# A change to a kernel

A Trainium2 kernel in raw Bass. Each change is traced through the code before it is run; then its result is given, and at the end why.

## The inputs

From the reference program:

~~~python
D_MODEL = 1024
BATCH = 1
SEQ = 512
DEPTH = 1
PLE_DIM = 256
A_HEADS = 8
A_HEAD_DIM = 64
A_WIDTH = A_HEADS * A_HEAD_DIM
DILATED_PATTERNS = ((128, 1), (512, 4), (2048, 16))
ATT_BLOCK = 128
B_HEADS = 4
B_HEAD_DIM = 128
B_WIDTH = B_HEADS * B_HEAD_DIM
CONV_WIDTH = 4
DELTA_CHUNK = 64
MIX_WIDTH = A_WIDTH + B_WIDTH
IN_SIZES = (A_WIDTH, A_WIDTH, A_WIDTH, B_WIDTH, B_WIDTH, B_WIDTH, B_WIDTH, B_HEADS, B_HEADS)
IN_COLS = sum(IN_SIZES)
N_EXPERTS = 32
TOP_K = 4
D_EXPERT = D_MODEL
SWIGLU_LIMIT = 7.0
SWIGLU_ALPHA = 1.702
MOE_BLOCK = 128
LN_EPS = 1e-5
RMS_EPS = 1e-6
L2_EPS = 1e-6
DEEPNORM_ALPHA = (2.0 * DEPTH) ** 0.25
DEEPNORM_BETA = (8.0 * DEPTH) ** -0.25
kernel_name = "hymba_dilated_deltanet_moe_deepnorm"
~~~

The reference program's inputs, by name, type and shape:

~~~text
x: float32 [1, 512, 1024]
p: float32 [1, 1, 512, 256]
w_in: float32 [1, 1024, 3592]
conv_w: float32 [1, 4, 1536]
a_log: float32 [1, 4]
dt_bias: float32 [1, 4]
gnorm_w: float32 [1, 128]
w_out: float32 [1, 1024, 1024]
ln1_g: float32 [1, 1024]
ln1_b: float32 [1, 1024]
w_router: float32 [1, 1024, 32]
b_router: float32 [1, 32]
w_gate_up: float32 [1, 32, 1024, 2048]
b_gate_up: float32 [1, 32, 2048]
w_down: float32 [1, 32, 1024, 1024]
b_down: float32 [1, 32, 1024]
w_ple_gate: float32 [1, 1024, 1024]
b_ple_gate: float32 [1, 1024]
w_ple_proj: float32 [1, 256, 1024]
ln2_g: float32 [1, 1024]
ln2_b: float32 [1, 1024]
~~~

## The kernel

This version passes the check below. Parts that the changes do not touch are left out, as marked.

~~~python
import math
from contextlib import ExitStack
import numpy as np
import concourse.bass as bass
from concourse import mybir
F32 = mybir.dt.float32
F32R = mybir.dt.float32r
BF16 = mybir.dt.bfloat16
I32 = mybir.dt.int32
U32 = mybir.dt.uint32
ALU = mybir.AluOpType
ACT = mybir.ActivationFunctionType
AX = mybir.AxisListType
P = 128
SEQ = 512
D = 1024
NT = SEQ // P
KD = D // P
# ... lines 19 to 21 left out
NE = 32
TOPK = 4
FE = 1024
KF = FE // P
TW = 2 * FE
BLOCK_TILES = KD + KF // 2
# ... lines 28 to 33 left out
BLK = KD * 512
# ... lines 35 to 63 left out
    return c
def table_rows():
    t = np.zeros((P, NE * CAP // P * 4), np.int32)
    t[:, 0::4] = SKIP
    t[:, 1::4] = SKIP
    return t
def payload():
    t = np.zeros((P, NT, TOPK, 4), np.int32)
    for tt in range(NT):
        tok = tt * P + np.arange(P)
        t[:, tt, :, 0] = tok[:, None]
        t[:, tt, :, 1] = tok[:, None] * TOPK + np.arange(TOPK)
    return t.reshape(P, NT * TOPK * 4)
def hybrid_layer(nc, x, xT, pT, w_in, conv_w, a_log, dt_bias, gnorm_w, w_out, ln1_g, ln1_b,
                 w_router, b_router, w_gate_up, b_gate_up, w_down, b_down,
                 w_ple_gate, b_ple_gate, w_ple_proj, ln2_g, ln2_b, consts, table0, pay0, out):
    ctx = ExitStack()
    with ctx:
        def sb(name, shape, dt=F32):
            return ctx.enter_context(nc.sbuf_tensor(name, shape, dt))
        def sem(name):
            return ctx.enter_context(nc.semaphore(name))
        x1_rows = nc.dram_tensor("x1_rows", (SEQ, D), F32, kind="Internal").ap()
        x1_cols = nc.dram_tensor("x1_cols", (P, KD, SEQ), F32, kind="Internal").ap()
        y_rows = nc.dram_tensor("y_rows", (SEQ * TOPK, D), F32, kind="Internal").ap()
        table = nc.dram_tensor("dispatch_table", (NE * CAP, 4), I32, kind="Internal").ap()
        bias_parts = nc.dram_tensor("bias_parts", (NE, 3, 2 * FE), BF16, kind="Internal").ap()
        with nc.sbuf_tensor("W", [P, 3 * FE * KD], F32) as W:
            pass
        WR = sb("WR", [P, 3 * FE * KD], F32R)
        def w_in_view(ring, s):
            return ring[:, s * BLK:(s + 1) * BLK].rearrange("p (k n) -> p k n", k=KD)
        w_in_raw = [w_in_view(W, s) for s in range(SLOTS)]
        w_in_lo = [w_in_view(WR, s) for s in range(SLOTS)]
        w_in_hi = [w_in_view(WR, SLOTS + s) for s in range(2)]
        XTH = w_in_view(WR, SLOTS + 2)
        gu_tile = [W[:, k * 2 * FE:(k + 1) * 2 * FE] for k in range(KD)]
        dn_tile = [W[:, (2 * KD + k) * FE:(2 * KD + k + 1) * FE] for k in range(KF)]
        LT = W[:, 0:2048].rearrange("p (h n) -> p h n", h=HB)
        KB = W[:, 2048:4096].rearrange("p (h n) -> p h n", h=HB)
        KDEC = W[:, 4096:6144].rearrange("p (h n) -> p h n", h=HB)
        VB = W[:, 6144:8192].rearrange("p (h n) -> p h n", h=HB)
        AT = W[:, 8192:10240].rearrange("p (h n) -> p h n", h=HB)
# ... lines 107 to 114 stand in the diff
        S2 = sb("S2", [P, 3, SEQ])
        with ExitStack() as front:
            def sf(name, shape):
                return front.enter_context(nc.sbuf_tensor(name, shape, F32))
            with nc.sbuf_tensor("XA", [P, KD, SEQ], F32) as XA:
                pass
            XTL = front.enter_context(nc.sbuf_tensor("XTL", [P, KD, SEQ], F32R))
            MXA = sf("MXA", [P, 4, SEQ])
            PT = sf("PT", [P, 4, SEQ])
            DT = sf("DT", [P, 12, SEQ])
            VT = sf("VT", [P, NT, SEQ])
        w_hi = sb("w_hi", [P, 2, TW], F32R)
        w_lo = sb("w_lo", [P, 2, TW], F32R)
        xh, xl, ah, al = (sb(n, [P, KD, P], F32R) for n in ("xh", "xl", "ah", "al"))
        ET = sb("ET", [P, 4, FE])
        g_t, u_t, s_t, y_t = (ET[:, j, :] for j in range(4))
        MXB = XA[:, 0:4, :]
        ST = [XA[:, 4, :], XA[:, 5, :]]
        VN = XA[:, 6, :]
        YT = XA[:, 7, :]
        X1T = DT[:, 4:12, :]
# ... lines 136 to 144 stand in the diff
        ones = C[:, C_ONES:C_ONES + P]
        upper = C[:, C_UPPER:C_UPPER + P]
        negm = C[:, C_NEGM:C_NEGM + P]
        strict = C[:, C_STRICT:C_STRICT + P]
        w_ba = sb("w_ba", [P, KD, 2 * HB])
        w_ba_hi, w_ba_lo = (sb(n, [P, KD, 2 * HB], F32R) for n in ("w_ba_hi", "w_ba_lo"))
        cw = sb("cw", [P, 12, 4])
        na = sb("na", [P, HB])
        dtb = sb("dtb", [P, HB])
        nw = sb("nw", [P, P])
        w_rt = sb("w_rt", [P, KD, NE])
        b_rt = sb("b_rt", [NE, 1])
        logitT = DT[0:NE, 1, :]
        b_dn = XA[0:NE, 6:8, :].rearrange("p a n -> p (a n)")
        b_pg = (VT[0:1, 2, :], S2[0:1, 2, :])
        small = sb("small", [P, 512])
        cols = [small[:, j * 16:(j + 1) * 16] for j in range(32)]
        BA = small[:, 0:32]
        BAT = S2[0:2 * HB, 2, :]
        BETA, GG, GC, GL, EGC, EGL, EKD, BKE, XX, E1, SP1 = cols[2:13]
        nmax, den, rden = (small[:, 208 + 32 * j:240 + 32 * j] for j in range(3))
        MS, RSD = cols[19], cols[20]
        stat = small[:, 336:336 + 12]
        mv = small[:, 348:350]
        std = small[:, 350:354]
        rstd = small[:, 354:358]
        shift_by = small[:, 358:362]
        junk = sb("junk", [P, P])
        eps_l2, eps_rms, eps_ln, one_c = (sb(n, [P, 1]) for n in ("eps_l2", "eps_rms", "eps_ln", "one_c"))
        s_ple = (XA[:, 4:6, :], ET[:, 1, :].rearrange("p (a n) -> p a n", a=2))
        logit = sb("logit", [P, NT, NE])
        topv = sb("topv", [P, NT, 8])
        topi = sb("topi", [P, NT, 8], U32)
        topf = sb("topf", [P, NT, TOPK])
        gate = sb("gate", [P, NT, TOPK])
        gsum = sb("gsum", [P, NT, 1])
        memb = sb("memb", [P, NT, NE])
        onehot = S2[:, 2, :].rearrange("p (n e) -> p n e", e=NE)
        work = DT[:, 1, :].rearrange("p (n e) -> p n e", e=NE)
        rowf = sb("rowf", [P, NT * TOPK])
        rowi = sb("rowi", [P, NT * TOPK], U32)
        gmat = sb("gmat", [P, NT, NE])
# ... lines 187 to 201 left out
        ld_x0 = [sem(f"ld_x0_{q}") for q in range(4)]
        ld_w = [sem(f"ld_w{j}") for j in range(SLOTS)]
        def w_in_loads(blk):
            return 16 * (blk // SLOTS + (1 if blk % SLOTS else 0))
        ld_wout, ld_x, ld_ln, ld_ple = (sem(n) for n in ("ld_wout", "ld_x", "ld_ln", "ld_ple"))
        PLE_LOADS = (16 * 4, 16 * 8)
        st_bias, st_table, st_x1, ld_slots = (sem(n) for n in ("st_bias", "st_table", "st_x1", "ld_slots"))
        ld_gu = [sem(f"ld_gu{k}") for k in range(KD)]
        ld_dn = [sem(f"ld_dn{q}") for q in range(KF // 2)]
        ld_bias, ld_xslot, st_out = (sem(n) for n in ("ld_bias", "ld_xslot", "st_out"))
        ld_y = [[sem(f"ld_y{t}_{pair}") for pair in range(2)] for t in range(NT)]
        (split_done, x_hi, x_lo, wi_hi, wi_lo, proj_done, evac_done, conv_done, ba_split, ba_mm, ba_rows, ba_done, silu_done,
         sc_mm, sc_read, sc_exp, sc_max, p_norm, tr_mm, tr_evac, o_mm, o_evac,
         sq_done, nrm_mm, nrm_ln, nrm_rs, nrm_done, gates_f, gc_mm, gsc_done,
         dp_bc, dp_arg, dp_kb, dp_e, dp_dec, dp_decs, dp_la, dp_lt, dp_tr, dp_kdec, dp_kbvb, dp_qdec,
         dt_ready, dt_mm, dd_ready, inv_a, inv_t1, inv_b, w_mm, w_evac,
         st_zero, scan_v, scan_vn, scan_s, scan_st, scan_o, sq_sum, rms_done, y_norm, y_gated, yt_mm, mix_ready,
         mix_mm, mix_read, ln_mv, ln_std, x1_ready, xt_mm, xt_evac,
         rt_t, rt_biased, rt_mm, rt_memb, pos_mm, route_exp, route_e, gm_ready, gT_mm, gT_evac, extra_ready,
         ple_gmm, ple_mm, ple_sig, ple_read, rows_ready, tab_done,
         dch, ach) = (sem(n) for n in (
            "split_done x_hi x_lo wi_hi wi_lo proj_done evac_done conv_done ba_split ba_mm ba_rows ba_done silu_done "
            "sc_mm sc_read sc_exp sc_max p_norm tr_mm tr_evac o_mm o_evac "
            "sq_done nrm_mm nrm_ln nrm_rs nrm_done gates_f gc_mm gsc_done "
            "dp_bc dp_arg dp_kb dp_e dp_dec dp_decs dp_la dp_lt dp_tr dp_kdec dp_kbvb dp_qdec "
            "dt_ready dt_mm dd_ready inv_a inv_t1 inv_b w_mm w_evac "
            "st_zero scan_v scan_vn scan_s scan_st scan_o sq_sum rms_done y_norm y_gated yt_mm mix_ready "
            "mix_mm mix_read ln_mv ln_std x1_ready xt_mm xt_evac "
            "rt_t rt_biased rt_mm rt_memb pos_mm route_exp route_e gm_ready gT_mm gT_evac extra_ready "
            "ple_gmm ple_mm ple_sig ple_read rows_ready tab_done dch ach").split())
        (xg_zero, gathered, xgt_mm, xh_ready, xl_ready, hi_ready, lo_ready, hi_used, w_used, h_read, g_ready, sig_ready, m_ready,
         act_ready, at_mm, ah_ready, al_ready, y_evac, y_sent, dg_ready, gi_ready,
         fin_pair, fin_rstd, fin_scaled, fin_times, fin_done, pool_steps) = (sem(n) for n in (
            "xg_zero gathered xgt_mm xh_ready xl_ready hi_ready lo_ready hi_used w_used h_read g_ready sig_ready m_ready "
            "act_ready at_mm ah_ready al_ready y_evac y_sent dg_ready gi_ready "
            "fin_pair fin_rstd fin_scaled fin_times fin_done pool_steps").split())
        block = ctx.enter_context(nc.Block())
        w_in_k = w_in[0].rearrange("(k p) n -> p k n", p=P)
        w_out_k = w_out[0].rearrange("(k p) n -> p k n", p=P)
        w_pg_k = w_ple_gate[0].rearrange("(k p) n -> p k n", p=P)
        w_pj_k = w_ple_proj[0].rearrange("(k p) n -> p k n", p=P)
        gu_d = w_gate_up[0].rearrange("e (k p) n -> e k p n", p=P)
# ... lines 244 to 249 stand in the diff
            return i * BLOCK_TILES + KD + BLOCK_TILES - KF // 2
        DN_LAST = NE * BLOCK_TILES - KF // 2
        def extra_at(j):
            return j * BLOCK_TILES + NE * BLOCK_TILES
        QUARTERS = [slice(q, q + KD // 4) for q in range(0, KD, KD // 4)]
        HALVES = [slice(q, q + KD // 2) for q in range(0, KD, KD // 2)]
        def split_steps(blk):
            return 2 * (blk + 1) if blk else 0
        def bank_free(eng, g):
            if g >= 2:
                f = g - 2
                if f < 12:
                    eng.wait_ge(evac_done, f + 1)
                elif f < 24:
                    eng.wait_ge(conv_done, f - 11)
                else:
                    eng.wait_ge(evac_done, f - 11)
        @block.sync
        def _(sp):
            for part, loaded in zip(QUARTERS, ld_x0):
                sp.dma_start(XA[:, part, :], xT[:, part, :]).then_inc(loaded, 16)
                sp.dma_start(w_in_raw[0][:, part, :], w_in_k[:, part, 0:512]).then_inc(loaded, 16)
            sp.dma_start(w_in_raw[1], w_in_k[:, :, 512:1024]).then_inc(ld_w[1], 16)
            sp.dma_start(C[:, :], consts).then_inc(ld_c, 16)
            sp.dma_start(DT[0:NE, 0:4, :].rearrange("p a n -> p (a n)"), b_gate_up[0]).then_inc(ld_bgu, 16)
            sp.dma_start(w_in_raw[2], w_in_k[:, :, 1024:1536]).then_inc(ld_w[2], 16)
            sp.dma_start(w_ba[:, :, :], w_in_k[:, :, 3584:3592]).then_inc(ld_small, 16)
            sp.dma_start(cw[:, :, :], conv_w).then_inc(ld_small, 16)
            sp.dma_start(na[:, :], a_log.partition_broadcast(P)).then_inc(ld_small, 16)
            sp.dma_start(dtb[:, :], dt_bias.partition_broadcast(P)).then_inc(ld_small, 16)
            sp.dma_start(nw[:, :], gnorm_w.partition_broadcast(P)).then_inc(ld_small, 16)
            sp.dma_start(w_rt[:, :, :], w_router[0].rearrange("(k p) n -> p k n", p=P)).then_inc(ld_small, 16)
            sp.dma_start(b_rt[:, :], b_router.rearrange("o n -> n o")).then_inc(ld_small, 16)
            sp.dma_start(pay[:, :, :].rearrange("p n w -> p (n w)"), pay0).then_inc(ld_small, 16)
            sp.dma_start(table.rearrange("(p r) w -> p (r w)", p=P), table0).then_inc(st_table, 16)
            sp.wait_ge(split_done, 3)
            parts = DT[0:NE, 8:12, :].rearrange("p a n -> p (a n)").bitcast(BF16)
            sp.dma_start(bias_parts[:, 0, :], parts[:, 0:2 * FE]).then_inc(st_bias, 16)
            sp.dma_start(bias_parts[:, 1, :], parts[:, 2 * FE:4 * FE]).then_inc(st_bias, 16)
            low = DT[0:NE, 4:6, :].rearrange("p a n -> p (a n)").bitcast(BF16)
            sp.dma_start(bias_parts[:, 2, :], low[:, 0:2 * FE]).then_inc(st_bias, 16)
            for j in range(SLOTS, NBLK):
# ... lines 292 to 295 left out
            sp.dma_start(W[:, 16384:24576].rearrange("p (k n) -> p k n", k=KD), w_out_k).then_inc(ld_wout, 16)
# ... lines 297 to 302 left out
            sp.dma_start(LN[:, 0, :], ln1_g.partition_broadcast(P)).then_inc(ld_ln, 16)
            sp.dma_start(LN[:, 1, :], ln1_b.partition_broadcast(P)).then_inc(ld_ln, 16)
            sp.dma_start(S2[:, 0:2, :], pT).then_inc(ld_ple, 16)
            sp.dma_start(b_pg[0], b_ple_gate[:, 0:512]).then_inc(ld_ple, 16)
            sp.wait_ge(scan_o, NT)
            sp.dma_start(PG[0], w_pg_k[:, :, 0:512]).then_inc(ld_ple, 16)
            for k in range(6):
                sp.dma_start(gu_tile[k], gu_d[0, k]).then_inc(ld_gu[k], 16)
            sp.wait_ge(st_bias, 48)
            sp.dma_start(bias_t, bias_parts[0]).then_inc(ld_bias, 16)
            sp.wait_ge(x1_ready, 1)
            sp.dma_start(x1_rows[0:P, :], X1[:, 0, :]).then_inc(st_x1, 16)
            sp.wait_ge(mix_mm, NT)
            for q in range(KF // 2):
                sp.dma_start(dn_pair[q], dn_d[0, q]).then_inc(ld_dn[q], 16)
            sp.wait_ge(scan_vn, NT)
            sp.wait_ge(yt_mm, NT)
            sp.dma_start(b_dn, b_down[0]).then_inc(ld_wout, 16)
            for t in range(1, NT):
                sp.wait_ge(x1_ready, t + 1)
                sp.dma_start(x1_rows[t * P:(t + 1) * P, :], X1[:, t, :]).then_inc(st_x1, 16)
            sp.wait_ge(xt_evac, 2 * NT)
            sp.dma_start(x1_cols, X1T).then_inc(st_x1, 16)
            sp.wait_ge(tab_done, 16 * NT * TOPK)
            sp.dma_start(slots[:, :, :], table.rearrange("(e c) w -> c e w", c=CAP)[0:P]).then_inc(ld_slots, 16)
            sp.wait_ge(ple_mm, NT)
            for k in (6, 7):
                sp.dma_start(gu_tile[k], gu_d[0, k]).then_inc(ld_gu[k], 16)
            sp.dma_start(PJ[1], w_pj_k[:, :, 512:1024]).then_inc(ld_ple, 16)
            sp.dma_start(b_pg[1], b_ple_gate[:, 512:1024]).then_inc(ld_ple, 16)
            def load_gate_up(e, before):
                for k in range(KD):
                    sp.wait_ge(lo_ready, before + k + 1)
                    sp.dma_start(gu_tile[k], gu_d[e, k]).then_inc(ld_gu[k], 16)
                    if k == 2:
                        sp.wait_ge(w_used, before + 1)
                        sp.dma_start(bias_t, bias_parts[e]).then_inc(ld_bias, 16)
            def load_down(e, before):
                for q in range(KF // 2):
                    sp.wait_ge(lo_ready, before + q + 1)
                    sp.dma_start(dn_pair[q], dn_d[e, q]).then_inc(ld_dn[q], 16)
            load_gate_up(1, 0)
            load_gate_up(2, gu_at(1))
            load_down(1, dn_at(0))
# ... lines 347 to 356 stand in the diff
                    sp.wait_ge(y_sent, (j + NE) * 16)
# ... lines 358 to 368 stand in the diff
                for k in range(TOPK):
# ... lines 370 to 375 stand in the diff
                else:
                    sp.wait_ge(x1_ready, NT + 1)
                sp.dma_start(out[t * P:(t + 1) * P, :], X1[:, t, :]).then_inc(st_out, 16)
            sp.wait_ge(st_out, 16 * NT)
        @block.tensor
        def _(pe):
            mm, tr = nc.tensor.matmul, nc.tensor.transpose
            def project(g):
                blk, j = divmod(g, 4)
                bank_free(pe, g)
                js = slice(j * P, (j + 1) * P)
                for n, ks in enumerate(QUARTERS if blk == 0 else HALVES):
                    if g == 0:
                        pe.wait_ge(x_lo, n + 1)
                    if j == 0:
                        pe.wait_ge(wi_lo, split_steps(blk) + n + 1)
                    for k in range(ks.start, ks.stop):
                        for x, w in ((XTH, w_in_hi[blk % 2]), (XTL, w_in_hi[blk % 2]), (XTH, w_in_lo[blk % SLOTS])):
                            ends = dict(start=(k == 0 and x is XTH and w is w_in_hi[blk % 2]),
                                        stop=(k == KD - 1 and w is w_in_lo[blk % SLOTS]))
                            if blk in (2, 6):
                                last = mm(bank[g % 2], x[:, k, js], w[:, k, :], **ends)
                            else:
                                last = mm(bank[g % 2], w[:, k, js], x[:, k, :], **ends)
                last.then_inc(proj_done, 1)
            def scores(n):
                h, i = divmod(n, NT)
                r0, c = (h % 2) * EA, h // 2
                if n >= 2:
                    pe.wait_ge(sc_read, n - 1)
                mm(bank[2 + n % 2][:, 0:(i + 1) * P], QK[r0:r0 + EA, c, i * P:(i + 1) * P],
                   QK[r0:r0 + EA, 4 + c, 0:(i + 1) * P], start=True, stop=True).then_inc(sc_mm, 1)
            def transpose_probs(n):
                i = n % NT
                pe.wait_ge(p_norm, n + 1)
                if n >= 2:
                    pe.wait_ge(tr_evac, n - 1)
                for kt in range(i + 1):
                    last = tr(bank[4 + n % 2][:, kt * P:(kt + 1) * P], S2[:, n % 3, kt * P:(kt + 1) * P], ident)
                last.then_inc(tr_mm, 1)
            def attend(h):
                r0 = (h % 2) * EA
                pe.wait_ge(tr_evac, NT * (h + 1))
# ... lines 419 to 608 left out
            def ple_gate(n):
                half, t = divmod(n, NT)
                if t == 0:
                    pe.wait_ge(ld_ple, PLE_LOADS[half])
                if n == 0:
                    pe.wait_ge(y_norm, NT)
                    pe.wait_ge(xt_evac, 2)
                if n >= 2:
                    pe.wait_ge(ple_sig, n - 1)
                for k in range(KD):
                    mm(bank[2 + n % 2], (X1T, X1C)[half][:, k, t * P:(t + 1) * P], PG[half][:, k, :],
                       start=(k == 0), stop=False)
                mm(bank[2 + n % 2], ones[0:1, :], b_pg[half], start=False, stop=True).then_inc(ple_gmm, 1)
# ... lines 622 to 636 left out
            ple_gate(0)
# ... lines 638 to 646 left out
            def ple_rest(n):
                half, t = divmod(n, NT)
                s = slice(t * P, (t + 1) * P)
                if n == 0:
                    pe.wait_ge(gT_evac, 1)
                    pe.wait_ge(ld_wout, 32)
                if half == 0:
                    if n:
                        pe.wait_ge(ple_read, n)
                    for q in range(2):
                        mm(bank[6 + q], gT[:, s], b_dn[:, q * 512:(q + 1) * 512], start=True, stop=True)
                elif n >= 2:
                    pe.wait_ge(ple_read, n - 1)
                b = bank[PROJ_BANK[half] + n % 2]
                mm(b, S2[:, 0, s], PJ[half][:, 0, :], start=True, stop=False)
                mm(b, S2[:, 1, s], PJ[half][:, 1, :], start=False, stop=True).then_inc(ple_mm, 1)
# ... lines 663 to 680 left out
            def gate_up(i, at):
# ... lines 682 to 687 left out
                for k in range(KD):
                    pe.wait_ge(hi_ready, at + k + 1)
# ... lines 690 to 694 left out
                    pe.wait_ge(lo_ready, at + k + 1)
# ... lines 696 to 699 left out
            def down(i, at):
                pe.wait_ge(al_ready, i + 1)
                pe.wait_ge(y_evac, i + 1)
                for q in range(KF // 2):
                    pe.wait_ge(hi_ready, at + q + 1)
# ... lines 705 to 712 left out
                    pe.wait_ge(lo_ready, at + q + 1)
                    for j in range(2):
                        k = 2 * q + j
                        for n in range(2):
                            last = mm(bank[4 + n], ah[:, k, :], w_lo[:, q % 2, j * FE + n * 512:j * FE + (n + 1) * 512],
                                      start=False, stop=(k == KF - 1))
                    last.then_inc(w_used, 1)
            def rows_in(i):
                pe.wait_ge(gathered, i * 16 + 16)
                if not isinstance(i, int) or i >= 2:
                    pe.wait_ge(al_ready, i - 1)
                transpose_rows(i, xg, xgt_mm)
            def acts(i, rows):
                pe.wait_ge(act_ready, i + 1)
                pe.wait_ge(xl_ready, rows)
                transpose_rows(i, g_t, at_mm)
            ple_gate(1)
            ple_rest(0)
            for t in range(2, NT):
                ple_gate(t)
                ple_rest(t - 1)
            pe.wait_ge(gathered, 16)
            pe.wait_ge(extra_ready, 1)
            transpose_rows(0, xg, xgt_mm, first_bank=0)
            ple_rest(NT - 1)
            pe.wait_ge(ple_sig, NT)
            gate_up(0, gu_at(0))
            pe.wait_ge(ple_read, NT)
            rows_in(1)
            gate_up(1, gu_at(1))
            acts(0, 2)
            rows_in(2)
            down(0, dn_at(0))
            acts(1, 3)
            with pe.Fori(2, NE - 1) as i:
                gate_up(i, gu_at(i))
                rows_in(i + 1)
                down(i - 1, dn_at(i - 1))
                acts(i, i + 2)
            gate_up(NE - 1, gu_at(NE - 1))
            down(NE - 2, dn_at(NE - 2))
            acts(NE - 1, NE)
            down(NE - 1, DN_LAST)
            pe.wait_ge(extra_ready, 1)
            n_extra = pe.value_load(extra_i[0:1, 32:33], min_val=0, max_val=15)
            with pe.If(n_extra > 0):
                with pe.Fori(0, n_extra) as j:
                    pe.wait_ge(al_ready, j + NE)
                    rows_in(j + NE)
# ... lines 762 to 772 stand in the diff
            chain = [0]
            def link(ins):
                chain[0] += 1
                ins.then_inc(ach, 1)
                act.wait_ge(ach, chain[0])
            def w_in_upper(blk):
                for n, ks in enumerate(QUARTERS if blk == 0 else HALVES):
                    if blk == 0:
                        act.wait_ge(ld_x0[n], 32)
                        A(XTH[:, ks, :], XA[:, ks, :], ACT.Copy).then_inc(x_hi, 1)
                    else:
                        act.wait_ge(ld_w[blk % SLOTS], w_in_loads(blk))
                    if blk >= 2:
                        act.wait_ge(proj_done, 4 * (blk - 1))
                    A(w_in_hi[blk % 2][:, ks, :], w_in_raw[blk % SLOTS][:, ks, :], ACT.Copy).then_inc(wi_hi, 1)
            w_in_upper(0)
            w_in_upper(1)
            act.wait_ge(ld_small, 128)
            act.wait_ge(dch, 1)
            A(w_ba_hi[:, :, :], w_ba[:, :, :], ACT.Copy).then_inc(ba_split, 1)
            link(A(na[:, :], na[:, :], ACT.Exp))
            link(nc.scalar.mul(na[:, :], na[:, :], -1.0))
            for g in range(12):
                if g in (4, 8):
                    w_in_upper(g // 4 + 1)
                act.wait_ge(proj_done, g + 1)
                blk, j = divmod(g, 4)
                dst = (QK[:, j, :], QK[:, 4 + j, :], VT[:, j, :])[blk]
                A(dst, bank[g % 2], ACT.Copy).then_inc(evac_done, 1)
            def exps(n):
                i = n % NT
                act.wait_ge(sc_max, n + 1)
                s = S2[:, n % 3, 0:(i + 1) * P]
                A(s, s, ACT.Exp, bias=nmax[:, n:n + 1], accum_out=den[:, n:n + 1]).then_inc(sc_exp, 1)
            def evac_probs(n):
                h, i = divmod(n, NT)
                act.wait_ge(tr_mm, n + 1)
                if h:
                    act.wait_ge(o_mm, h)
                A(PT[:, 0:i + 1, i * P:(i + 1) * P],
                  bank[4 + n % 2][:, 0:(i + 1) * P].rearrange("p (k n) -> p k n", n=P), ACT.Copy).then_inc(tr_evac, 1)
            def evac_out(h):
                r0 = (h % 2) * EA
# ... lines 816 to 936 left out
            x1_evac(2)
            deviation(3)
            x1_evac(3)
            act.wait_ge(route_e, 3)
            A(gate[:, :, :], gate[:, :, :], ACT.Exp).then_inc(route_exp, 1)
            act.wait_ge(gT_mm, 1)
            A(gT, bank[0][0:NE, :], ACT.Copy).then_inc(gT_evac, 1)
            def ple_sigmoid(n):
                act.wait_ge(ple_gmm, n + 1)
                if n >= 2:
                    act.wait_ge(ple_read, n - 1)
                A(s_ple[n // NT][:, n % 2, :], bank[2 + n % 2], ACT.Sigmoid).then_inc(ple_sig, 1)
            for t in range(NT):
                ple_sigmoid(t)
                if t == NT - 1:
                    act.wait_ge(xgt_mm, 1)
                    A(xh[:, :, :], PS[:, 0:2, :].rearrange("p b n -> p (b n)").rearrange("p (k n) -> p k n", k=KD),
                      ACT.Copy).then_inc(xh_ready, 1)
                if t == 1:
                    act.wait_ge(ld_gu[0], 16)
                    A(w_hi[:, 0, :], gu_tile[0], ACT.Copy).then_inc(hi_ready, 1)
            six_seven = PS[:, 6:8, :].rearrange("p b n -> p (b n)").rearrange("p (k n) -> p k n", k=KD)
            def rows_out(i):
                act.wait_ge(xgt_mm, i + 1)
                A(xh[:, :, :], six_seven, ACT.Copy).then_inc(xh_ready, 1)
            def sigmoid(i):
                act.wait_ge(g_ready, i + 1)
                A(s_t, g_t, ACT.Sigmoid, scale=1.702).then_inc(sig_ready, 1)
            def acts_out(i):
                act.wait_ge(at_mm, i + 1)
                A(ah[:, :, :], six_seven, ACT.Copy).then_inc(ah_ready, 1)
            def y_out(i, at):
                act.wait_ge(w_used, at + KF // 2)
                act.wait_ge(dg_ready, i + 1)
                A(y_t, PS[:, 4:6, :].rearrange("p b n -> p (b n)"), ACT.Copy,
                  scale=d_idx[:, 1:2].bitcast(F32)).then_inc(y_evac, 1)
            def hi_parts(i, raws, loads, at, first, last):
                for k in range(first, last):
                    act.wait_ge(loads[k], i * 16 + 16)
                    if not isinstance(at, int) or at + k >= 2:
                        act.wait_ge(hi_used, at + k - 1)
                        act.wait_ge(lo_ready, at + k - 1)
# ... lines 979 to 986 stand in the diff
            hi_gu(0, gu_at(0), 1, KD)
            rows_out(1)
            sigmoid(0)
            def turn(i, rows=True, first=False):
                hi_gu(i, gu_at(i), 0, 2)
                if first:
                    hi_gu(i, gu_at(i), 2, KD)
                    acts_out(i - 1)
                else:
                    y_out(i - 2, dn_at(i - 2))
                    acts_out(i - 1)
                    hi_gu(i, gu_at(i), 2, KD)
                hi_dn(i - 1, dn_at(i - 1), 0, 2)
                if rows:
                    rows_out(i + 1)
                sigmoid(i)
                hi_dn(i - 1, dn_at(i - 1), 2, 4)
            turn(1, first=True)
# ... lines 1005 to 1014 stand in the diff
            with act.If(n_extra > 0):
                with act.Fori(0, n_extra) as j:
                    rows_out(j + NE)
                    hi_gu(j + NE, extra_at(j), 0, KD)
                    sigmoid(j + NE)
                    acts_out(j + NE)
                    hi_dn(j + NE, extra_at(j) + KD, 0, 4)
                    y_out(j + NE, extra_at(j) + KD)
            for t in range(NT):
                ple_sigmoid(NT + t)
                deviation(t, norm=1)
                if t < NT - 1:
                    act.wait_ge(fin_rstd, t + 1)
                    A(X1[:, t, :], X1[:, t, :], ACT.Identity, scale=rstd[:, t:t + 1],
                      bias=shift_by[:, t:t + 1]).then_inc(fin_scaled, 1)
        @block.vector
        def _(dve):
            V = nc.vector
            chain = [0]
            def link(ins):
                chain[0] += 1
                ins.then_inc(dch, 1)
                dve.wait_ge(dch, chain[0])
            V.memset(eps_l2[:, :], L2_EPS)
            V.memset(eps_rms[:, :], RMS_EPS)
            V.memset(eps_ln[:, :], LN_EPS)
            V.memset(one_c[:, :], 1.0)
            link(V.memset(ones3[:, :], 1.0))
            def w_in_lower(blk):
                for n, ks in enumerate(QUARTERS if blk == 0 else HALVES):
                    if blk == 0:
                        dve.wait_ge(x_hi, n + 1)
                        V.tensor_tensor(XTL[:, ks, :], XA[:, ks, :], XTH[:, ks, :].bitcast(F32),
                                        ALU.subtract).then_inc(x_lo, 1)
                    dve.wait_ge(wi_hi, split_steps(blk) + n + 1)
                    V.tensor_tensor(w_in_lo[blk % SLOTS][:, ks, :], w_in_raw[blk % SLOTS][:, ks, :],
                                    w_in_hi[blk % 2][:, ks, :].bitcast(F32), ALU.subtract).then_inc(wi_lo, 1)
            w_in_lower(0)
            w_in_lower(1)
            dve.wait_ge(ba_split, 1)
            V.tensor_tensor(w_ba_lo[:, :, :], w_ba[:, :, :], w_ba_hi[:, :, :].bitcast(F32),
                            ALU.subtract).then_inc(ba_split, 1)
            dve.wait_ge(ld_bgu, 16)
            b32 = DT[0:NE, 0:4, :].rearrange("p a n -> p (a n)")
            rest = DT[0:NE, 4:8, :].rearrange("p a n -> p (a n)")
            parts = DT[0:NE, 8:12, :].rearrange("p a n -> p (a n)").bitcast(BF16)
            hi, mid = parts[:, 0:2 * FE], parts[:, 2 * FE:4 * FE]
            low = DT[0:NE, 4:6, :].rearrange("p a n -> p (a n)").bitcast(BF16)
            link(V.tensor_copy(hi, b32))
            link(V.tensor_tensor(rest, b32, hi, ALU.subtract))
            link(V.tensor_copy(mid, rest))
            link(V.tensor_tensor(b32, rest, mid, ALU.subtract))
            V.tensor_copy(low, b32).then_inc(split_done, 3)
# ... lines 1068 to 1240 left out
            def residual(c):
# ... lines 1242 to 1247 left out
                if c == 0:
                    dve.wait_ge(ld_ln, 32)
# ... lines 1250 to 1328 left out
            for t in range(NT):
# ... lines 1330 to 1339 left out
                if t == 1:
                    dve.wait_ge(hi_ready, 1)
                    V.tensor_tensor(w_lo[:, 0, :], gu_tile[0], w_hi[:, 0, :].bitcast(F32),
                                    ALU.subtract).then_inc(lo_ready, 1)
            six_seven = PS[:, 6:8, :].rearrange("p b n -> p (b n)").rearrange("p (k n) -> p k n", k=KD)
            def lo_parts(raws, at, first, last):
                for k in range(first, last):
                    dve.wait_ge(hi_ready, at + k + 1)
                    if not isinstance(at, int) or at + k >= 2:
                        dve.wait_ge(w_used, at + k - 1)
                    V.tensor_tensor(w_lo[:, k % 2, :], raws[k], w_hi[:, k % 2, :].bitcast(F32),
                                    ALU.subtract).then_inc(lo_ready, 1)
            def clamp(i, at):
                dve.wait_ge(w_used, at + KD)
                if not isinstance(i, int) or i:
                    dve.wait_ge(at_mm, i)
                V.tensor_scalar(g_t, PS[:, 0:2, :].rearrange("p b n -> p (b n)"), 7.0, None,
                                ALU.min).then_inc(g_ready, 1)
                V.tensor_scalar(u_t, PS[:, 2:4, :].rearrange("p b n -> p (b n)"), 7.0, -7.0,
                                ALU.min, ALU.max).then_inc(h_read, 1)
                dve.wait_ge(sig_ready, i + 1)
                V.tensor_tensor(s_t, g_t, s_t, ALU.mult).then_inc(m_ready, 1)
            def swiglu(i):
                dve.wait_ge(h_read, i + 1)
                dve.wait_ge(m_ready, i + 1)
                V.scalar_tensor_tensor(g_t, u_t, 1.0, s_t, ALU.add, ALU.mult).then_inc(act_ready, 1)
            def rows_rest(i):
                dve.wait_ge(xh_ready, i + 1)
                V.tensor_tensor(xl[:, :, :], six_seven, xh[:, :, :].bitcast(F32), ALU.subtract).then_inc(xl_ready, 1)
            def acts_rest(i):
                dve.wait_ge(ah_ready, i + 1)
                V.tensor_tensor(al[:, :, :], six_seven, ah[:, :, :].bitcast(F32), ALU.subtract).then_inc(al_ready, 1)
            dve.wait_ge(ple_read, NT)
            lo_parts(gu_tile, gu_at(0), 1, KD)
            rows_rest(1)
            clamp(0, gu_at(0))
            swiglu(0)
            def turn(i, rows=True, first=False):
                lo_parts(gu_tile, gu_at(i), 0, 2)
                if first:
                    lo_parts(gu_tile, gu_at(i), 2, KD)
                    acts_rest(i - 1)
                else:
                    acts_rest(i - 1)
                    lo_parts(gu_tile, gu_at(i), 2, KD)
                lo_parts(dn_raw, dn_at(i - 1), 0, 2)
                clamp(i, gu_at(i))
                lo_parts(dn_raw, dn_at(i - 1), 2, 3)
                swiglu(i)
                if rows:
                    rows_rest(i + 1)
                lo_parts(dn_raw, dn_at(i - 1), 3, 4)
            turn(1, first=True)
# ... lines 1393 to 1401 stand in the diff
                with dve.Fori(0, n_extra) as j:
                    rows_rest(j + NE)
                    lo_parts(gu_tile, extra_at(j), 0, KD)
                    clamp(j + NE, extra_at(j))
                    swiglu(j + NE)
                    acts_rest(j + NE)
                    lo_parts(dn_raw, extra_at(j) + KD, 0, 4)
            def add_ple(t):
                ple_product(NT + t)
                half = X1[:, t, 512:1024]
                V.tensor_tensor(half, half, s_ple[1][:, t % 2, :], ALU.add).then_inc(ple_read, 1)
                dve.wait_ge(ple_read, NT + t + 1)
            add_ple(0)
            for t in range(NT):
                row = X1[:, t, :]
                dve.wait_ge(ld_y[t][1], 32)
                for k in (2, 3):
                    link(V.tensor_tensor(row, row, y_in(t, k), ALU.add))
                dve.wait_ge(fin_pair, t + 1)
                link(V.tensor_tensor(row, row, y_in(t, 0), ALU.add))
                if t:
                    add_ple(t)
                if t < NT - 1:
                    moments(t, norm=1)
                    dve.wait_ge(ln_std, NT + t + 1)
                    link(V.reciprocal(rstd[:, t:t + 1], std[:, t:t + 1]))
                    V.scalar_tensor_tensor(shift_by[:, t:t + 1], mv[:, 0:1], -1.0, rstd[:, t:t + 1], ALU.mult,
                                           ALU.mult).then_inc(fin_rstd, 1)
                else:
                    dve.wait_ge(ld_ln, 64)
                    centre(t, LN2[:, 0, :], norm=1)
                    divide_shift(t, LN2[:, 1, :], x1_ready, norm=1)
        @block.gpsimd
        def _(pool):
            G = nc.gpsimd
            pool.wait_ge(proj_done, 24)
            pool.wait_ge(silu_done, 2)
            for n in range(8):
                G.tensor_tensor(SQ[:, n, :], DT[:, n, :], DT[:, n, :], ALU.mult).then_inc(sq_done, 1)
            pool.wait_ge(proj_done, 28)
            G.memset(ST[0], 0.0).then_inc(st_zero, 1)
            pool.wait_ge(ld_c, 16)
# ... lines 1444 to 1511 left out
            n_extra = pool.value_load(extra_i[0:1, 32:33], min_val=0, max_val=15)
            with pool.If(n_extra > 0):
                with pool.Fori(0, n_extra) as j:
# ... lines 1515 to 1524 left out
            def shift(t):
                pool.wait_ge(fin_scaled, t + 1)
                G.tensor_tensor(X1[:, t, :], X1[:, t, :], LN2[:, 0, :], ALU.mult).then_inc(fin_times, 1)
                pool.wait_ge(fin_times, t + 1)
                G.tensor_tensor(X1[:, t, :], X1[:, t, :], LN2[:, 1, :], ALU.add).then_inc(fin_done, 1)
            pool.wait_ge(ld_ln, 64)
# ... lines 1531 to 1537 left out
def kernel(**inputs):
# ... lines 1539 to 1543 left out
    arrays = {
# ... lines 1545 to 1554 left out
        "ln2_g": a["ln2_g"].reshape(D), "ln2_b": a["ln2_b"].reshape(D),
# ... lines 1556 to 1565 left out
~~~

## The check

Each version is built for the chip and then run in the instruction-level simulator with its race detector on. The run must end, and the outputs must be finite and agree with the reference within bounds. A version can fail by a data race, a semaphore race, a deadlock, NaN or inf, wrong values, a read of memory that it has not written, or a refusal by the build. The simulator fills memory that was never written with NaN and refuses most reads of bytes that still belong to an earlier tile. The race detector takes semaphore waits and drains, with what follows from them, as order. Queue order serves between TensorE's matmuls and transposes, except in the row-tile case below; on another engine it does not order a compute instruction's write after an earlier compute instruction's read, whatever the distance. It also counts as data races, when nothing orders them, two engines on one PSUM bank and 32-partition quadrant, reads included; two matmuls from different row tiles of one tiling mode into one bank and quadrant; and two Pool instructions in which different Q7 cores both read or both write the same 16 partitions, the cores being counted from each operand's start partition. A wait on an engine's compute instruction covers its earlier compute instructions. Most reads of SBUF or PSUM bytes last written under another tensor's name are refused, padding included.

## Change 1, to the kernel above

~~~diff
--- before.py
+++ after.py
@@ -107,8 +107,8 @@
         T1 = W[:, 10240:12288].rearrange("p (h n) -> p h n", h=HB)
         SQ = W[:, (SLOTS + 1) * BLK:(SLOTS + 2) * BLK].rearrange("p (n c) -> p n c", n=8)
         DD = W[:, 12288:16384].rearrange("p (h c s n) -> p h c s n", h=HB, c=NT, s=2)
-        PG = [W[:, o:o + BLK].rearrange("p (k n) -> p k n", k=KD) for o in (6 * TW, 2 * TW)]
-        X1C = W[:, 0:BLK].rearrange("p (k n) -> p k n", k=KD)
+        PG = [W[:, o:o + BLK].rearrange("p (k n) -> p k n", k=KD) for o in (6 * TW, 6 * TW)]
+        X1C = W[:, 4 * TW:6 * TW].rearrange("p (k n) -> p k n", k=KD)
         QK = sb("QK", [P, KD, SEQ])
         X1 = QK[:, :, :].rearrange("p k n -> p (k n)").rearrange("p (t n) -> p t n", t=NT)
         ZT = sb("ZT", [P, NT, SEQ])
@@ -136,9 +136,9 @@
         xg = ZT[:, 0:2, :].rearrange("p a n -> p (a n)")
         PJ = (VT[:, 0:2, :], ZT[:, 2:4, :])
         LN = PT[:, :, :].rearrange("p a n -> p (a n)").rearrange("p (k n) -> p k n", k=2)
-        LN2 = W[:, 4 * TW:5 * TW].rearrange("p (k n) -> p k n", k=2)
+        LN2 = W[:, 8 * TW:9 * TW].rearrange("p (k n) -> p k n", k=2)
         def y_in(t, k):
-            tile = ((6, 7), (9, 10), (5, 8), (11, 6))[t][k // 2]
+            tile = ((0, 1), (2, 3), (9, 10), (11, 0))[t][k // 2]
             return W[:, tile * TW + (k % 2) * D:tile * TW + (k % 2 + 1) * D]
         C = sb("C", [P, C_TOTAL])
         ident = C[:, C_IDENT:C_IDENT + P]
@@ -244,6 +244,7 @@
         dn_d = w_down[0].rearrange("e (q j p) n -> e q p j n", p=P, j=2)
         dn_raw = [W[:, (KD + q) * TW:(KD + q + 1) * TW] for q in range(KF // 2)]
         dn_pair = [t.rearrange("p (j n) -> p j n", j=2) for t in dn_raw]
+        dn_last = gu_tile[0:KF // 2]
         def gu_at(i):
             return 0 if isinstance(i, int) and i == 0 else i * BLOCK_TILES - KF // 2
         def dn_at(i):
@@ -347,10 +348,13 @@
             with sp.Fori(2, NE - 1) as i:
                 load_gate_up(i + 1, gu_at(i))
                 load_down(i, dn_at(i - 1))
-            load_down(NE - 1, dn_at(NE - 2))
+            for q in range(KF // 2):
+                sp.wait_ge(lo_ready, gu_at(NE - 1) + q + 1)
+                sp.dma_start(dn_last[q].rearrange("p (j n) -> p j n", j=2), dn_d[NE - 1, q]).then_inc(ld_dn[q], 16)
             sp.wait_ge(extra_ready, 1)
             n_extra = sp.value_load(extra_i[0:1, 32:33], min_val=0, max_val=15)
             with sp.If(n_extra > 0):
+                sp.wait_ge(lo_ready, NE * BLOCK_TILES)
                 with sp.Fori(0, n_extra) as j:
                     e = sp.value_load(extra_i[0:1, bass.ds(j, 1)], min_val=0, max_val=NE - 1)
                     row = sp.value_load(extra_i[0:1, bass.ds(j + 16, 1)], min_val=0, max_val=NE * CAP - P)
@@ -358,11 +362,9 @@
                     sp.dma_start(xslot[:, :], table[bass.ds(row, P), :]).then_inc(ld_xslot, 16)
                     load_gate_up(e, extra_at(j - 1))
                     load_down(e, extra_at(j - 1) + KD)
-            sp.wait_ge(lo_ready, extra_at(n_extra - 1) + 5)
+            sp.wait_ge(lo_ready, extra_at(n_extra - 1) + KD)
             sp.dma_start(X1C, x1_cols).then_inc(ld_ple, 16)
             sp.dma_start(PG[1], w_pg_k[:, :, 512:1024]).then_inc(ld_ple, 16)
-            sp.dma_start(LN2[:, 0, :], ln2_g.partition_broadcast(P)).then_inc(ld_ln, 16)
-            sp.dma_start(LN2[:, 1, :], ln2_b.partition_broadcast(P)).then_inc(ld_ln, 16)
             sp.wait_ge(y_sent, (n_extra + NE) * 16)
             for t in range(NT):
                 rows = y_rows[t * P * TOPK:(t + 1) * P * TOPK, :].rearrange("(p k) n -> p k n", k=TOPK)
@@ -370,6 +372,9 @@
                     if (t, k) == (3, 2):
                         sp.wait_ge(ln_mv, NT + 1)
                     sp.dma_start(y_in(t, k), rows[:, k, :]).then_inc(ld_y[t][k // 2], 16)
+                if t == 0:
+                    sp.dma_start(LN2[:, 0, :], ln2_g.partition_broadcast(P)).then_inc(ld_ln, 16)
+                    sp.dma_start(LN2[:, 1, :], ln2_b.partition_broadcast(P)).then_inc(ld_ln, 16)
             for t in range(NT):
                 if t < NT - 1:
                     sp.wait_ge(fin_done, t + 1)
@@ -762,11 +767,9 @@
                     gate_up(j + NE, extra_at(j))
                     acts(j + NE, j + NE + 1)
                     down(j + NE, extra_at(j) + KD)
-            ple_gate(NT)
-            for t in range(1, NT):
+            for t in range(NT):
                 ple_gate(NT + t)
-                ple_rest(NT + t - 1)
-            ple_rest(2 * NT - 1)
+                ple_rest(NT + t)
         @block.scalar
         def _(act):
             A = nc.scalar.activation
@@ -979,8 +982,8 @@
                     A(w_hi[:, k % 2, :], raws[k], ACT.Copy).then_inc(hi_ready, 1)
             def hi_gu(i, at, first, last):
                 hi_parts(i, gu_tile, ld_gu, at, first, last)
-            def hi_dn(i, at, first, last):
-                hi_parts(i, dn_raw, ld_dn, at, first, last)
+            def hi_dn(i, at, first, last, raws=dn_raw):
+                hi_parts(i, raws, ld_dn, at, first, last)
             act.wait_ge(ple_read, NT)
             act.wait_ge(st_x1, 16 * (NT + 1))
             A(junk[:, 0:1], one_c[:, :], ACT.Copy).then_inc(y_evac, 1)
@@ -1005,10 +1008,10 @@
             with act.Fori(2, NE - 1) as i:
                 turn(i)
             turn(NE - 1, rows=False)
-            hi_dn(NE - 1, DN_LAST, 0, 2)
+            hi_dn(NE - 1, DN_LAST, 0, 2, dn_last)
             y_out(NE - 2, dn_at(NE - 2))
             acts_out(NE - 1)
-            hi_dn(NE - 1, DN_LAST, 2, 4)
+            hi_dn(NE - 1, DN_LAST, 2, 4, dn_last)
             y_out(NE - 1, DN_LAST)
             act.wait_ge(extra_ready, 1)
             n_extra = act.value_load(extra_i[0:1, 32:33], min_val=0, max_val=15)
@@ -1393,9 +1396,9 @@
             with dve.Fori(2, NE - 1) as i:
                 turn(i)
             turn(NE - 1, rows=False)
-            lo_parts(dn_raw, DN_LAST, 0, 2)
+            lo_parts(dn_last, DN_LAST, 0, 2)
             acts_rest(NE - 1)
-            lo_parts(dn_raw, DN_LAST, 2, 4)
+            lo_parts(dn_last, DN_LAST, 2, 4)
             dve.wait_ge(extra_ready, 1)
             n_extra = dve.value_load(extra_i[0:1, 32:33], min_val=0, max_val=15)
             with dve.If(n_extra > 0):
~~~

### Trace

1. Hunks in order.
- PG[1] moves from W tiles 2,3 to 6,7 (TW = 2048, 12 tiles). X1C moves from tiles 0,1 to 4,5.
- LN2 moves from tile 4 to 8. `y_in` takes tiles (0,1), (2,3), (9,10), (11,0).
- New name `dn_last = gu_tile[0:KF // 2]`, W tiles 0 to 3.
- SP: the last expert's down load goes to `dn_last` behind `gu_at(NE - 1) + q + 1`. The extras get an added wait `lo_ready, NE * BLOCK_TILES`. The tail wait becomes `extra_at(n_extra - 1) + KD`, and the LN2 loads move behind the t = 0 `y_in` loads.
- PE: the half-1 order becomes gate, rest, gate, rest.
- ACT: `hi_dn` gains `raws`, and the last two calls pass `dn_last`. DVE: the last two `lo_parts` calls take `dn_last`.

2. Numbers. BLOCK_TILES = 8 + 4 = 12. `gu_at(1)` = 8, `dn_at(0)` = 16, `gu_at(2)` = 20, `dn_at(1)` = 28. Near the end: `gu_at(30)` = 356, `dn_at(29)` = 364, `gu_at(31)` = 368, `dn_at(30)` = 376, `DN_LAST` = 380, `NE * BLOCK_TILES` = 384. DVE's `lo_ready` runs through these ranges in that order.

3. Are tiles 0 to 3 free when `dn_last[q]` is loaded? The wait is `lo_ready` >= 369 + q. Increment 369 + q is DVE's subtract that reads `gu_tile[q]` of expert 31, and that subtract first did `dve.wait_ge(hi_ready, at + k + 1)`, so ACT's copy of the tile is over too. Both readers are covered, and no gate-up load of an expert 32 follows. The bytes carry the name W throughout, so the name is right.

4. Does the new load keep the counts of `ld_dn[q]`? Each expert adds 16 to each `ld_dn[q]`. Expert 30's copy in `hi_parts` waits `act.wait_ge(loads[k], i * 16 + 16)` = 496; expert 31's waits 512. The totals agree.

5. Are the two loads on one `ld_dn[q]` apart in time? First trips: `load_down(1, dn_at(0))` waits `lo_ready` >= 17 + q, the split of expert 0's down tile, which itself followed ACT's wait for 16 on `ld_dn[q]`. So the second increment comes only after the first wait. Middle trip, i = 10: `load_down(10, dn_at(9))` waits 125 + q, the split of expert 9's tile, with the same result. In the old last trip `load_down(NE - 1, dn_at(NE - 2))` waited 377 + q, after expert 30's tile was consumed.

6. New last trip. The loop's last pass, i = 30, issues expert 30's down load q after `lo_ready` >= 365 + q. SP then leaves the loop and issues expert 31's down load q after `lo_ready` >= 369 + q. Increments 369 to 372 are gate-up tiles 0 to 3 of expert 31. In DVE's `turn(31)` they come from `lo_parts(gu_tile, gu_at(i), 0, 2)` and the start of the 2..KD call, both ahead of `lo_parts(dn_raw, dn_at(i - 1), 0, 2)`. ACT likewise does all of `hi_gu(31, ...)` before `hi_dn(30, ..., 0, 2)`.

7. Does anything before 369 + q wait for expert 30's down load to land? The steps that reach it wait on `ld_gu`, `hi_used`, `w_used`, `at_mm` and `ah_ready` for experts 29 to 31. PE's `down(29)` uses expert 29's tiles. `hi_dn(30, dn_at(30), 0, 2)` is the first printed wait for 496 on `ld_dn[0]`, and it stands behind all eight gate-up copies of expert 31. No line orders that wait before the issue of expert 31's load.

8. Consequence for q = 0. `ld_dn[0]` is 480 after expert 29. Two DMAs of 16 can then be in flight on it, one into tile 8 (expert 30) and one into tile 0 (expert 31), while ACT waits for 496. Either DMA's increments, or a mixture, can meet that wait. Both come from SP, but the Trainium skill's DMA page says completion is not FIFO per issuing engine, and that with two DMAs in flight on one semaphore a wait can pass before the earlier has landed. The same holds for q = 1 to 3. This is a semaphore race on `ld_dn[q]`, and through it ACT could read `dn_raw[q]` too early.

9. The extras. The added 384 wait covers `dn_last` in tiles 0 to 3 before `load_gate_up(e, extra_at(-1))`, whose own thresholds start at 373 and would not suffice. Tiles 8 to 11 were consumed at 380. For later j, `extra_at(j - 1) + k + 1` follows the previous extra's gate-up splits. This closes.

10. The tail. With n_extra = 0 the wait is 372 + 8 = 380, past expert 31's gate-up range, which ends at 376; tiles 4 to 7 are free for X1C and PG[1]. With extras it is the end of the last gate-up range. `y_in` into 0 to 3 and 9 to 11, and LN2 into 8, follow `y_sent` for every block, which implies the down splits ended. Tile 0's reuse at (3, 2) keeps the wait `ln_mv, NT + 1`, which follows DVE's add of `y_in(0, 0)`; Pool's pair lines are left out, but DVE waits `fin_pair` first. X1C, PG[1] and LN2 overlap no `y_in` tile.

11. `ld_ln` still ends at 64, and the readers of the LN2 loads wait for 64. They follow the t = 0 loads without holding SP back: SP issues LN2 before its (3, 2) wait, so no cycle appears.

12. PE order. `ple_gate(4)` waits for 128 on `ld_ple`, counting PJ[1], b_pg[1], X1C and PG[1]; `ple_rest(4)` waits `ple_read` >= 3. For n = 5 the waits are `ple_sig` >= 4 and `ple_read` >= 4, both met by earlier work. For n = 7 they are `ple_sig` >= 6 and `ple_read` >= 6, which ACT and DVE reach without it. The definition of `PROJ_BANK` is left out; each bank keeps its reader waits.

13. Weighing. Space, names and tile lifetimes hold. The one fault is steps 6 to 8: the early release of expert 31's down load removed the order that kept `ld_dn[q]` to one load at a time. It exists on every run, since the order is missing whatever the timing. The expected report is a semaphore race on `ld_dn`; the early read of `dn_raw` is its secondary effect.

Verdict before the run: it fails with a semaphore race (chance of passing: 10 in 100).

### Result

The version failed with a semaphore race.

~~~text
SemaphoreRace: Activation (I-3994) waits for semaphore $126 ld_dn0 >= 496, which can be met by SP (I-265) (incremented it to 496) and also by SP (I-293) (incremented it to 512): on hardware the wait may pass after either.
~~~

## Trying a fix

Step 8 found this: `ld_dn0` is `ld_dn[0]`, 496 is ACT's wait for expert 30, I-265 its load, I-293 expert 31's early load to 512. The early load needs its own count; finished `ld_x0[q]`, at 32, gives it without delay, and extras' `ld_dn` waits drop by 16.

~~~diff
--- before.py
+++ after.py
@@ -351,5 +351,5 @@
             for q in range(KF // 2):
                 sp.wait_ge(lo_ready, gu_at(NE - 1) + q + 1)
-                sp.dma_start(dn_last[q].rearrange("p (j n) -> p j n", j=2), dn_d[NE - 1, q]).then_inc(ld_dn[q], 16)
+                sp.dma_start(dn_last[q].rearrange("p (j n) -> p j n", j=2), dn_d[NE - 1, q]).then_inc(ld_x0[q], 16)
             sp.wait_ge(extra_ready, 1)
             n_extra = sp.value_load(extra_i[0:1, 32:33], min_val=0, max_val=15)
@@ -1009,8 +1009,8 @@
                 turn(i)
             turn(NE - 1, rows=False)
-            hi_dn(NE - 1, DN_LAST, 0, 2, dn_last)
+            hi_parts(2, dn_last, ld_x0, DN_LAST, 0, 2)
             y_out(NE - 2, dn_at(NE - 2))
             acts_out(NE - 1)
-            hi_dn(NE - 1, DN_LAST, 2, 4, dn_last)
+            hi_parts(2, dn_last, ld_x0, DN_LAST, 2, 4)
             y_out(NE - 1, DN_LAST)
             act.wait_ge(extra_ready, 1)
@@ -1022,5 +1022,5 @@
                     sigmoid(j + NE)
                     acts_out(j + NE)
-                    hi_dn(j + NE, extra_at(j) + KD, 0, 4)
+                    hi_dn(j + NE - 1, extra_at(j) + KD, 0, 4)
                     y_out(j + NE, extra_at(j) + KD)
             for t in range(NT):
~~~

ACT passed `ld_x0[q]` >= 32 long before `lo_ready` reaches 369 + q, so the new increment to 48 disturbs no printed wait, and `hi_parts` with 2 waits for 48. `ld_dn[q]` ends the main experts at 496; extra j then waits for 512 + 16j, which matches its load. No semaphore or space is added. The risk is a left-out user of `ld_x0`, or a fault in the new tail order that the race hid; both look smaller than the chance of success. Chance of passing: 85 in 100.

The patched version passed the check.

The run confirms that the patched version passes the whole check; it was not run on a chip. No run shows on its own the shifted wait of the extras. The patch cures the fault: `ld_dn[q]` no longer counts expert 31's load, and the only load that `ld_x0[q]` counts beyond 32 is issued after ACT's wait for 32. The early release stays, no order is added, and no overlap is given up. `ld_gu[q]` could have served too, with the extras' gate-up waits for q = 0 to 3 raised by 16.

## Why change 1 failed

In the kernel before the change, `load_down(NE - 1, dn_at(NE - 2))` waited for the split of expert 30's own tile, and so kept one load at a time on each semaphore.

The deciding rule stands in the Trainium skill's DMA page: two DMAs in flight on one semaphore can satisfy a wait before the earlier has landed. A chip could therefore copy stale `dn_raw` bytes (not run).

The trace in hindsight. The forecast of the trace was right, and steps 6 to 8 decided it. The like races at q = 1 to 3 were not run separately.

Steps 10 and 12 leaned partly on left-out lines (the Pool pair adds, `PROJ_BANK`). The patched version keeps the moved tiles, the LN2 loads and the gate/rest order, so those doubts are settled for the check. The trace named the early `dn_raw` read as a consequence, not a second fault; the patched version does not have it.

To carry over. When a load is issued earlier, check its completion semaphore as well as its buffer: the old wait may also have kept a second DMA from being in flight on that semaphore before the earlier load's wait had passed.
